# A change to a kernel

A Trainium2 kernel in raw Bass. Each change is traced through the code before it is run; then its result is given, and at the end why.

## The inputs

From the reference program:

~~~python
D_MODEL = 1024
BATCH = 1
SEQ = 512
DEPTH = 2
DEC_BATCH = 8
DEC_SEQ = 8
PAST_LEN = 2048
PAGE_SIZE = 128
N_EVEN = (DEPTH + 1) // 2
N_ODD = DEPTH // 2
RMS_EPS = 1e-6
D_A = D_MODEL // 2
POOL_WINDOWS = (2, 4, 8, 16)
POOL_GROUP = D_A // len(POOL_WINDOWS)
POOL_HIST = max(POOL_WINDOWS) - 1
H_B = 4
HD_B = 64
D_B = H_B * 2 * HD_B
Q_BLOCK = 128
D_C = D_MODEL // 2
CONV_W = 3
D_WINDOWS = ((128, 1), (512, 4), (2048, 16))
H_DG = 8
HD_D = 64
D_DG = H_DG * HD_D
D_FF = 4 * D_MODEL
D_IN_AB = D_A + 3 * D_B
D_IN_CD = 3 * D_C + 3 * len(D_WINDOWS) * D_DG
D_MIX_AB = D_A + D_B
D_MIX_CD = D_C + D_DG
kernel_name = "hybrid_pool_diffattn_shortconv_dilated_step"
_drawn_inputs = setup_inputs
def setup_inputs(seed: int = 0) -> dict:
    key = jax.random.key(seed)
    ks = jax.random.split(key, 24)
    f32 = jnp.float32
    n_pages = PAST_LEN // PAGE_SIZE
    n_pool = (DEC_BATCH * n_pages * 5) // 4
    def nrm(k, shape, scale=1.0):
        return jax.random.normal(k, shape, f32) * scale
    page_table = jax.random.permutation(ks[0], n_pool)[:DEC_BATCH * n_pages].reshape(DEC_BATCH, n_pages).astype(jnp.int32)
    d_bufs = [nrm(ks[1 + g], (N_ODD, DEC_BATCH, min(w, PAST_LEN), 2, H_DG, HD_D)) for g, (w, _) in enumerate(D_WINDOWS)]
    return {
        'x_prompt': nrm(ks[4], (BATCH, SEQ, D_MODEL)),
        'x_sample': nrm(ks[5], (DEC_BATCH, DEC_SEQ, D_MODEL)),
        'state_a_pool': nrm(ks[6], (N_EVEN, DEC_BATCH, POOL_HIST, D_A)),
        'cache_b_kv': nrm(ks[7], (N_EVEN, n_pool, PAGE_SIZE, 2, H_B, 2 * HD_B)),
        'state_c_conv': nrm(ks[8], (N_ODD, DEC_BATCH, CONV_W - 1, D_C)),
        'cache_d0_kv': d_bufs[0],
        'cache_d1_kv': d_bufs[1],
        'cache_d2_kv': d_bufs[2],
        'page_table': page_table,
        'norm_mix_g': 1.0 + nrm(ks[9], (DEPTH, D_MODEL), 0.05),
        'norm_mlp_g': 1.0 + nrm(ks[10], (DEPTH, D_MODEL), 0.05),
        'norm_out_g': 1.0 + nrm(ks[11], (D_MODEL,), 0.05),
        'w_in_ab': nrm(ks[12], (N_EVEN, D_MODEL, D_IN_AB), D_MODEL ** -0.5),
        'w_out_ab': nrm(ks[13], (N_EVEN, D_MIX_AB, D_MODEL), D_MIX_AB ** -0.5),
        'a_mix': nrm(ks[14], (N_EVEN, len(POOL_WINDOWS), POOL_GROUP, POOL_GROUP), POOL_GROUP ** -0.5),
        'a_scale': 1.0 + nrm(ks[15], (N_EVEN, D_A), 0.1),
        'b_lam': nrm(ks[16], (N_EVEN, 4, HD_B), 0.1),
        'b_subln_g': 1.0 + nrm(ks[17], (N_EVEN, 2 * HD_B), 0.05),
        'w_in_cd': nrm(ks[18], (N_ODD, D_MODEL, D_IN_CD), D_MODEL ** -0.5),
        'w_out_cd': nrm(ks[19], (N_ODD, D_MIX_CD, D_MODEL), D_MIX_CD ** -0.5),
        'c_conv_w': nrm(ks[20], (N_ODD, CONV_W, D_C), CONV_W ** -0.5),
        'w_up': nrm(ks[21], (DEPTH, D_MODEL, D_FF), D_MODEL ** -0.5),
        'w_down': nrm(ks[22], (DEPTH, D_FF, D_MODEL), D_FF ** -0.5),
    }
def setup_inputs(seed=0):
    import zlib
    import numpy as np
    out = dict(_drawn_inputs(seed))
    spreads = {}
    factors = {}
    for name, (base, spread) in spreads.items():
        noise = np.random.default_rng([zlib.crc32(name.encode()), seed]).standard_normal(out[name].shape)
        drawn = base * np.exp(spread * noise) if base else spread * noise
        out[name] = __import__('jax').numpy.asarray(drawn.astype(out[name].dtype))
    for name, factor in factors.items():
        out[name] = (out[name] * factor).astype(out[name].dtype)
    return out
~~~

## The kernel

This version passes the check below. Parts that the changes do not touch are left out, as marked.

~~~python
from contextlib import ExitStack, contextmanager
import numpy as np
import concourse.bass as bass
from concourse import mybir
F32 = mybir.dt.float32
F32R = mybir.dt.float32r
I32 = mybir.dt.int32
ALU = mybir.AluOpType
ACT = mybir.ActivationFunctionType
AX = mybir.AxisListType
ds = bass.ds
P = 128
D = 1024
KT_N = D // P
SEQ, NB, TS = 512, 8, 8
NS = NB * TS
# ... lines 17 to 23 left out
WIN, DIL = (128, 512, 2048), (1, 4, 16)
FF = 4 * D
T_AB, T_OA, T_M0 = 0, 16, 24
T_CD = T_M0 + 64
# ... lines 28 to 96 left out
def build(nc, a):
    with ExitStack() as ctx:
        sem = lambda name: ctx.enter_context(nc.semaphore(name))
# ... lines 100 to 235 left out
        vout = sem("vout")
# ... lines 237 to 258 left out
        q_zero, rtok_ready = sem("q_zero"), sem("rtok_ready")
        def tok_cols(v, g, c):
            if g == 0:
                return v[:, 128 * c:128 * c + 128]
            if g == 1:
                return v.rearrange("p (l r) -> p r l", r=4)[:, c, :]
            return v.rearrange("p (l c r) -> p c r l", c=4, r=4)[:, c, :, :]
        def proj_cols(v, g, c):
            return tok_cols(v, g if g < 2 else 0, c)
        GO = (2, 1, 0)
        items1, duos1 = [], []
        for g in GO:
            for c in range(4):
                keys = (c - 1, c) if g == 0 and c else (c,)
                heads = 4 // len(keys)
                for t0 in range(0, 4, heads):
                    for par in range(2):
                        items1.append((g, c, par, range(t0, t0 + heads), keys))
                duos1.append(len(items1) // 2)
        PAIRS1 = [range(0, duos1[3]), range(duos1[3], duos1[7]), range(duos1[7], duos1[11])]
        NB0 = 5
        STEPS = ([(2, b, tuple(range(4 * h, 4 * h + 4))) for b in range(NB) for h in range(2)]
                 + [(1, b, (0, 1, 2, 3)) for b in range(NB)] + [(0, b, (0,)) for b in range(NB)])
        N_ST = len(STEPS)
        PAGE0 = [sum(len(st[2]) for st in STEPS[:n]) for n in range(N_ST + 1)]
        PAGE_STEP = [n for n in range(N_ST) for _ in STEPS[n][2]]
        KT_A = [sum(max(1, len(st[2]) // 2) for st in STEPS[:n]) for n in range(N_ST + 1)]
        KT_D = [sum(len(st[2]) // 2 for st in STEPS[:n]) for n in range(N_ST + 1)]
        part1 = lambda n: n % 2 if n < 16 else n // 8
        staged1 = lambda n: n // 2 if n < 16 else n - 8
        last_of = lambda e: 2 * e + 1 if e < 8 else e + 8
        S1_KT, S1_SC, S1_WT, S1_OUT = (bank[4], bank[7]), bank[5], bank[6], bank[7][:, 0:P]
        T_SIDE = T_CD + 12
        def conv_tile(q):
            return "chbchb"[q // 2], 2 * (q // 6) + q % 2
        def each_sequence(engine, body):
            body(0)
            with engine.Fori(1, NB - 1) as b:
                body(b)
            body(NB - 1)
        SCORES, WEIGHTS, OUTPUT = bank[2], bank[3], bank[6][:, 0:P]
        P0_SCORES, P0_WEIGHTS, P0_OUTPUT = pp[2], bank[7], bank[7][:, 0:P]
        def chunks(i):
            return [(P * p, P, p) for p in range(4)] if i < 4 else [(0, NS, None)]
        def beside(m, first, stage, last):
            s, rest = divmod(m - first, 2)
            if rest == 0 and 0 <= s <= last:
                stage(s)
        def at_least(engine, semaphore, value):
            if not isinstance(value, int) or value > 0:
                engine.wait_ge(semaphore, value)
        def keys_beside(b, i, keys, pages):
            if i < 3:
                keys(b, i + 1, pages)
            elif i == 4 and b < NB - 1:
                keys(b + 1, 0, pages)
        def load_block(eng, kv, b, i, half):
            slot, ring, done = i % 2, (kring_v, vring_v)[kv], S0[f"{'kv'[kv]}{i % 2}{half}"]
            p0, p1 = 2 * half, 2 * half + 2
            page = [eng.value_load(pages[0:1, ds(b * 16 + (4 * i + p), 1)], min_val=0,
                                   max_val=a["cache_b_kv"].shape[1] - 1) for p in range(p0, p1)]
            if kv == 0:
                at_least(eng, S0["kt_ps"], b * 16 + (4 * (i - 2) + p1))
            else:
                at_least(eng, S0["o_ps"], b * NB0 + (i - 1 if i >= 2 else i + 3 - NB0))
            for p in range(p0, p1):
                eng.dma_start(ring[slot][:, p, :],
                              a["cache_b_kv"][0][ds(page[p - p0], 1)].rearrange("o t v h e -> (o t) v (h e)")
                              [:, kv, :]).then_inc(done, 16)
        def loaded(b, i):
            return (2 * b + 1 + i // 2) * 32
        def load_page(eng, kv, j):
            g, b, cols = STEPS[PAGE_STEP[j]]
            s_ = cols[j - PAGE0[PAGE_STEP[j]]]
            src = a[f"cache_d{g}_kv"][0][b].rearrange("(i s) v h e -> i s v (h e)", s=DIL[g])[:, s_, kv, :]
            if kv == 0:
                if j >= NK:
                    eng.wait_ge(s1_kt_ps, j - NK + 1)
                eng.dma_start(kring1[j % NK][:, :], src).then_inc(k1_loaded[j % NK], 16)
            else:
                if j >= NV:
                    eng.wait_ge(s1_o_ps, PAGE_STEP[j - NV] + 1)
                eng.dma_start(vring1[j % NV][:, :], src).then_inc(v1_loaded[j % NV], 16)
        stored = [not (T == 3 and c < 3) for T in range(4) for c in range(5)]
        V_STORES = [sum(stored[0:5 * T + 5]) for T in range(4)]
        K1_STORES = [[sum(stored[5 * t + c] for t in range(1, T + 1)) for c in range(5)] for T in range(4)]
        block = ctx.enter_context(nc.Block())
        @block.sync
        def _(sp):
            def unit(w, col, n, slot, wait=True):
                if wait:
                    sp.wait_ge(wlo_ready, 2 * n - 2)
                sp.dma_start(raw_v[slot].rearrange("p k j n -> p k (j n)"),
                             w.rearrange("(k p) n -> p k n", p=P)[:, :, ds(col, 256)]).then_inc(raw_loaded[slot], 16)
            def matrix(w, t0, n_tiles, first=0):
                if n_tiles // 4 - first == 1:
                    for s in range(2):
                        unit(w, 512 * first + 256 * s, t0 // 2 + 2 * first + s, s)
                    return
                with sp.Fori(first, n_tiles // 4) as i:
                    for s in range(2):
                        unit(w, i * 512 + 256 * s, i * 2 + t0 // 2 + s, s)
            def mlp_weights(L, t0):
                up, down = a["w_up"][L], a["w_down"][L].rearrange("(c k) n -> c k n", c=4)
                with sp.Fori(0, 4) as c:
                    with sp.Fori(0, 2) as i:
                        for s in range(2):
                            unit(up, c * 1024 + i * 512 + 256 * s, c * 8 + i * 2 + t0 // 2 + s, s)
                    with sp.Fori(0, 2) as i:
                        for s in range(2):
                            sp.wait_ge(wlo_ready, (c * 8 + i * 2 + (t0 // 2 + 4 + s)) * 2 - 2)
                            sp.dma_start(raw_v[s].rearrange("p k j n -> p k (j n)"),
                                         down[ds(c, 1), :, ds(i * 512 + 256 * s, 256)]
                                         .rearrange("o (k p) n -> p (o k) n", p=P)).then_inc(raw_loaded[s], 16)
            def cache_blocks():
                def sequence(b):
                    for i in range(4):
                        after = (b, i + 2) if i < 2 else None if isinstance(b, int) and b == NB - 1 else (b + 1, i - 2)
                        for half in range(2 if after else 0):
                            load_block(sp, 0, *after, half)
                for half in range(2):
                    load_block(sp, 0, 0, 1, half)
                each_sequence(sp, sequence)
            def store_tokens(T, out_p, out_s, g):
                k_buf = k_tok1 if T else [k_tok[j % 2] for j in range(5)]
                k_out = kout1 if T else [kout[j % 2] for j in range(5)]
                for c in range(5):
                    n = 5 * T + c
                    for kv, done in ((0, tk_done), (1, tv_done)):
                        if not stored[n]:
                            continue
                        sp.wait_ge(done, n + 1)
                        if c < 4:
                            src = k_buf[c][:, :] if kv == 0 else v_all[:, c, :]
                            v = out_p[0, 0].rearrange("t v h e -> t v (h e)")[:, kv, :]
                            if T == 0:
                                dst = v[P * c:P * c + P, :]
                            elif g == 0:
                                dst = v
# ... lines 398 to 404 stand in the diff
                            dst = v[:, v.shape[1] - TS:, kv, :]
                        sp.dma_start(dst, src).then_inc(k_out[c] if kv == 0 else vout, 16)
            w_ab, w_oa = a["w_in_ab"][0], a["w_out_ab"][0]
            def half_x(h):
                cols = slice(512 * h, 512 * h + 512)
                sp.dma_start(x_tok[:, 0:4, cols], a["x_prompt"][0].rearrange("(t p) d -> p t d", p=P)[:, :, cols]
                             ).then_inc(s_x2[h], 16)
                sp.dma_start(x_tok[0:NS, 4, cols], a["x_sample"].rearrange("b t d -> (b t) d")[:, cols]
                             ).then_inc(s_x2[h], 16)
            sp.dma_start(con[:, 0:P], a["consts"][:, 0:P]).then_inc(s_const, 16)
            half_x(0)
            sp.wait_ge(s_const, 16)
            unit(w_ab, 0, 0, 0, wait=False)
            sp.wait_ge(s_x2[0], 32)
            half_x(1)
            unit(w_ab, 256, 1, 1, wait=False)
            sp.dma_start(con[:, P:NC_], a["consts"][:, P:NC_]).then_inc(s_rest, 16)
            sp.dma_start(lam_in[:, :], a["b_lam"][0].rearrange("a d -> (a d)").partition_broadcast(P)).then_inc(s_lam, 16)
            sp.dma_start(hist_tok[0:120, :], a["state_a_pool"][0].rearrange("b t c -> (b t) c")).then_inc(s_hist, 16)
            sp.dma_start(a_mix[:, :].rearrange("p (g d) -> p g d", g=4),
                         a["a_mix"][0].rearrange("g c d -> c g d")).then_inc(s_hist, 16)
            sp.dma_start(pages[0:1, :], a["page_table"].rearrange("(o b) n -> o (b n)", o=1)).then_inc(s_page, 16)
            sp.wait_ge(s_page, 16)
            load_block(sp, 0, 0, 0, 0)
            load_block(sp, 0, 0, 0, 1)
            matrix(w_ab, T_AB, 16, first=1)
            unit(w_oa, 0, T_OA // 2, 0)
            unit(w_oa, 256, T_OA // 2 + 1, 1)
            sp.wait_ge(rows_done, 1)
            sp.dma_start(a["new_pool_prompt"][0, 0], e2[0][49:64, :]).then_inc(rows_out, 16)
            sp.dma_start(a["new_pool_sample"][0][:, 7:15, :], e2[0][NS:P, :]).then_inc(rows_out, 16)
            store_tokens(0, a["new_bkv_prompt"], a["new_bkv_sample"], 0)
            sp.wait_ge(tile_done, T_AB + 16)
            cache_blocks()
            unit(w_oa, 512, T_OA // 2 + 2, 0)
            unit(w_oa, 768, T_OA // 2 + 3, 1)
            mlp_weights(0, T_M0)
            w_cd, w_oc = a["w_in_cd"][0], a["w_out_cd"][0]
            def cd_unit(n):
                if n < 18:
                    unit(w_cd, 1536 + 1536 * GO[n // 6] + 256 * (n % 6), T_CD // 2 + n, n % 2)
                elif n < 24:
                    unit(w_cd, (512, 1024, 0, 768, 1280, 256)[n - 18], T_CD // 2 + n, n % 2)
                else:
                    unit(w_oc, 256 * (n - 24), T_CD // 2 + n, n % 2)
            cd_unit(0)
            cd_unit(1)
            sp.wait_ge(b_ready, 8 + 32)
            sp.dma_start(conv_tok[0:16, :], a["state_c_conv"][0].rearrange("b t c -> (b t) c")).then_inc(s_hist, 16)
            sp.wait_ge(tile_done, T_CD)
            for j in range(NK):
                load_page(sp, 0, j)
            for j in range(NV):
                load_page(sp, 1, j)
            sp.wait_ge(a_ready, 24)
            sp.wait_ge(xsq_ready, 16)
            sp.dma_start(a["x_spill"], x[:, :]).then_inc(x_spilled, 16)
            for n in range(2, 8):
                cd_unit(n)
            store_tokens(1, a["new_d2_prompt"], a["new_d2_sample"], 2)
            for i in range(36):
                if i % 2 == 0:
                    cd_unit(8 + i // 2)
                if 3 <= i < N_ST + 3:
                    for j in range(PAGE0[i - 3] + NV, min(PAGE0[i - 2] + NV, PAGE0[N_ST])):
                        load_page(sp, 1, j)
                if i < N_ST:
                    for j in range(PAGE0[i] + NK, min(PAGE0[i + 1] + NK, PAGE0[N_ST])):
                        load_page(sp, 0, j)
                if i == 11:
                    store_tokens(2, a["new_d1_prompt"], a["new_d1_sample"], 1)
                if i == 23:
                    store_tokens(3, a["new_d0_prompt"], a["new_d0_sample"], 0)
            sp.wait_ge(x_spilled, 16)
            sp.wait_ge(cb_ps, 19)
            sp.wait_ge(kout1[4], 16 * K1_STORES[3][4])
            sp.dma_start(x[:, :], a["x_spill"]).then_inc(x_spilled, 16)
            sp.wait_ge(cb_done, 20)
            sp.dma_start(a["new_conv_prompt"][0, 0], conv_rows[NS - 2:NS, :]).then_inc(rows_out, 16)
            for j in range(2):
# ... lines 485 to 496 left out
            sp.wait_ge(vout, 16 * V_STORES[3])
# ... lines 498 to 502 left out
        def _(pe):
# ... lines 504 to 546 left out
            def token_major(T, k_tiles, v_tiles, g):
                for c in range(5):
                    for kv, (ps, done) in enumerate(((tk_ps, tk_done), (tv_ps, tv_done))):
                        bk = bank[4 + c % 2 + 2 * kv]
                        if c >= 2:
                            pe.wait_ge(done, 5 * T + c - 1)
                        rows = P if c < 4 else NS
                        for i in range(4):
                            tile = (k_tiles, v_tiles)[kv][:, i, :]
                            src = proj_cols(tile[:, 0:SEQ], g, c) if c < 4 else tile[:, SEQ:N]
                            last = pe.transpose(bk[0:rows, P * i:P * i + P], src, ident)
# ... lines 558 to 733 left out
            def tile(T, beside_k=None):
                s = T % 2
                pe.wait_ge(wlo_ready, T + 1)
                pe.wait_ge(acc_free, T + 1)
                for k in range(KT_N):
                    if T == T_CD:
# ... lines 740 to 941 left out
            def row_sums(src, bk):
                for t in range(5):
                    rows = P if t < 4 else NS
                    pe.matmul(bk[0:rows, t:t + 1], src[:, P * t:P * t + rows], ones[:, 0:1], start=True, stop=True)
                pe.matmul(bk[NS:P, 4:5], src[:, SEQ:N], ones[:, 0:1], start=True, stop=True).then_inc(ms_ready, 1)
# ... lines 947 to 956 left out
        def _(dve):
# ... lines 958 to 991 left out
            def to_proj(group0=0):
                def evac(G, i, q):
                    dst = proj[:, ds(i * (4 * N) + (4 * group0 + q) * N, N)].rearrange("p (h c) -> p h c", h=2)
                    dve.tensor_tensor(dst, acc_h[q % 2], r_h, ALU.mult).then_inc(acc_free, 1)
# ... lines 996 to 1038 left out
            def token_major(T, g, parts=range(5)):
                for c in parts:
                    dve.wait_ge(tv_ps, 5 * T + c + 1)
                    if c == 0 and T:
                        dve.wait_ge(vout, 16 * V_STORES[T - 1])
                    dst, rows = (v_all[:, c, :], P) if c < 4 else (v_s[0:NS, g, :], NS)
                    dve.tensor_copy(dst, bank[6 + c % 2][0:rows, :]).then_inc(tv_done, 1)
# ... lines 1046 to 1218 left out
            def project(gi, q, dst, acc_, r):
                if q < 4:
                    return dve.scalar_tensor_tensor(out=dst, in0=acc_, scalar=0.125, in1=r, op0=ALU.mult, op1=ALU.mult)
                return dve.tensor_tensor(dst, acc_, r, ALU.mult)
            def evac_streams(q):
                L0 = NH // 16
                dst = dst_tile(0, q)
                dp = dst[:, 0:SEQ].rearrange("p (r l) -> p r l", r=16)
# ... lines 1227 to 1230 left out
                project(0, q, dst[:, SEQ:N], a1[:, SEQ - NH:NH], rnorm[:, SEQ:N]).then_inc(acc_free, 1)
# ... lines 1232 to 1270 left out
            def group_output(d, bk):
# ... lines 1272 to 1274 left out
                dst = (o.rearrange("p i (l r) -> p r i l", r=4)[:, c, :, :] if GO[gi] == 1
                       else o[:, :, P * c:P * c + P])
                dve.tensor_copy(dst, bk.rearrange("p (i n) -> p i n", i=4)).then_inc(p1_o, 1)
# ... lines 1278 to 1332 left out
            def statistics(n, g):
                dve.wait_ge(cb_ps, 3 * n + g + 1)
                src, dst = bank[4][0:8, :].rearrange("p (c n) -> p c n", c=4), (nm, sm)[n][g][0:8, :]
                for c in range(4):
                    s_ = src[:, c, :]
                    if g == 2:
                        s_ = s_.rearrange("p (r l) -> p r l", r=4)
                    last = dve.tensor_copy(tok_cols(dst, g, c), s_)
# ... lines 1341 to 1372 left out
            def lo(k, src):
                dve.tensor_tensor(blk[:, k, :], src, bhk[:, k, :].bitcast(F32), ALU.subtract).then_inc(b_ready, 1)
# ... lines 1375 to 1429 left out
            for gi in range(4):
                for q in range(12):
                    T = T_CD + 12 * gi + q
                    if gi:
                        side(12 * (gi - 1) + q)
                    dve.wait_ge(tile_done, T + 1)
# ... lines 1436 to 1450 left out
                    split_lo((T + 2) // 4, (T + 2) % 4)
# ... lines 1452 to 1472 left out
        def _(act):
# ... lines 1474 to 1529 left out
            def token_major(T, parts=range(5)):
                for c in parts:
                    act.wait_ge(tk_ps, 5 * T + c + 1)
                    if T == 0 and c >= 2:
                        act.wait_ge(kout[c % 2], 16 * (c // 2))
                    if T > 1 and c == 4:
                        act.wait_ge(kout1[4], 16 * K1_STORES[T - 1][4])
                    rows = P if c < 4 else NS
                    act.activation((k_tok1[c] if T else k_tok[c % 2])[0:rows, :], bank[4 + c % 2][0:rows, :],
# ... lines 1539 to 1701 left out
            def hi(k, src):
                act.activation(bhk[:, k, :], src, ACT.Copy).then_inc(bhi_ready, 1)
# ... lines 1704 to 1728 left out
            for gi in range(4):
                for q in range(12):
                    T = T_CD + 12 * gi + q
                    if gi:
                        side(12 * (gi - 1) + q)
                    act.wait_ge(tile_done, T + 1)
                    split_hi((T + 2) // 4, (T + 2) % 4)
# ... lines 1736 to 1754 left out
        def _(pool):
# ... lines 1756 to 1759 left out
            def sum_squares(f, n=KT_N):
                for k in range(n):
                    pool.wait_ge(xsq_ready, 8 * f + k - 7)
                    src = zbuf[:, N * (k % 2):N * (k % 2) + N]
                    if k == 0:
                        pool.wait_ge(ms_ready, f)
                        pool.tensor_copy(sqsum[:, :], src).then_inc(sqs_done, 1)
                    else:
                        pool.wait_ge(sqs_done, 8 * f + k - 8)
                        pool.tensor_tensor(sqsum[:, :], sqsum[:, :], src, ALU.add).then_inc(sqs_done, 1)
# ... lines 1770 to 1805 left out
            def copy(dst, src):
                pool.dma_start(dst, src).then_inc(outs[3], 16)
# ... lines 1808 to 1845 left out
            def piece(g, b, row, rows, cut):
                dst, src = kept(g)
                f = lambda v, r: (v[ds(b, 1), ds(r, rows), :].rearrange("o t f -> (o t f)")
                                  .rearrange("(p q) -> p q", q=cut))
                copy(f(dst, row), f(src, row + TS))
# ... lines 1851 to 1895 left out
            for b in range(0, NB, 4):
                pool.wait_ge(tile_done, T_M1 + 25 + b // 2)
                dst, src = kept(0)
                copy(dst[b:b + 4, 0:WIN[0] - TS, :], src[b:b + 4, TS:WIN[0], :])
# ... lines 1900 to 1923 left out
~~~

## The check

Each version is built for the chip and then run in the instruction-level simulator with its race detector on. The run must end, and the outputs must be finite and agree with the reference within bounds. A version can fail by a data race, a semaphore race, a deadlock, NaN or inf, wrong values, a read of memory that it has not written, or a refusal by the build. The simulator fills memory that was never written with NaN and refuses most reads of bytes that still belong to an earlier tile.

## Change 1, to the kernel above

~~~diff
--- before.py
+++ after.py
@@ -398,7 +398,8 @@
                             elif g == 1:
                                 dst = v.rearrange("(l r) f -> r l f", r=4)[c]
                             else:
-                                dst = v.rearrange("(l c r) f -> c r l f", c=4, r=4)[c]
+                                dst = v.rearrange("(l c r) f -> c l r f", c=4, r=4)[c]
+                                src = src.rearrange("(r l) f -> l r f", r=4)
                         else:
                             src = k_buf[c][0:NS, :] if kv == 0 else v_s[0:NS, g, :]
                             v = out_s[0].rearrange("b t v h e -> b t v (h e)")
~~~

### Trace

1. The diff has one hunk, in `store_tokens`, in the `else` arm reached for `c < 4`, `T != 0`, `g == 2`. Two lines change. The DRAM destination view goes from `-> c r l f` to `-> c l r f`. The SBUF source gets a new view `src.rearrange("(r l) f -> l r f", r=4)`. The buffers touched are `k_tok1[c]` and `v_all[:, c, :]` as sources and `a["new_d2_prompt"]` as destination. No semaphore, count, PSUM bank or allocation is altered.

2. Which calls reach it? `store_tokens(1, a["new_d2_prompt"], a["new_d2_sample"], 2)` does, with T=1, g=2. `store_tokens(2, ..., 1)` and `store_tokens(3, ..., 0)` take the other arms, and `store_tokens(0, ..., 0)` takes `if T == 0`. So eight DMAs change: c=0..3, each for kv=0 and kv=1. The c=4 pair goes through the outer `else`, which sets its own `src`.

3. Does the pairing of tokens still hold? `proj_cols` for g=2 calls `tok_cols(v, 0, c)`, that is, columns 128c..128c+127. `evac_streams` lays a tile out as `"p (r l) -> p r l", r=16`, with 32 values of l per stream. The transpose therefore puts stream 4c+r, position l on partition 32r+l, which is token 16l+4c+r. The old destination walks r, then l, and matches partitions 0..127. The new pair walks l, then r: element (l=0, r=1) is token 4c+1 and should come from partition 32. Middle element (l=16, r=2) is token 256+4c+2 from partition 80, and the last (31,3) is token 496+4c+3 from partition 127. As algebra the pairing is right, and both sides have shape [32, 4, 512].

4. Is the order of events unchanged? `sp.wait_ge(done, n + 1)` still precedes both stores. With n=5..8 the waits are for 6..9. Each store still ends in `.then_inc(k_out[c] if kv == 0 else vout, 16)`, and `act.wait_ge(kout1[4], ...)` and `dve.wait_ge(vout, 16 * V_STORES[T - 1])` see the same totals. V_STORES[0]=5 and V_STORES[1]=10 stay as they were, because `stored` is untouched. Nothing is lost in the semaphores.

5. Is the new SBUF operand one that a DMA can address? Before, `src` was [128 partitions, 512]: dim 0 steps one partition, and the inner dimension stays in the row. After, dim 0 is l, with a step of one partition and count 32. Dim 1 is r, with a step of 32 partitions and count 4. Dim 2 is f. The Trainium skill's page on DMA bandwidth and descriptors says that an SBUF-side pattern whose non-leading dimension steps whole partitions builds and runs but mis-addresses: the partition comes from dim 0 alone, and later steps are applied inside that partition's row. Its exemption is for a destination walked through a shape register; this is a plain source.

6. Follow kv=1, c=0. The source is `v_all[:, 0, :]`. The row holds at least four chunks of 512 fp32, since c runs over 0..3: at least 8192 bytes. A step of 32 rows inside one partition is at least 262144 bytes, while the skill's SBUF page gives 224 KiB (229376 bytes) active per partition. So r=1 is already past the end of the partition for every l, and r=2, 3 lie further out. Only r=0, partitions 0..31, reads the intended bytes. Partitions 32..127 are never reached.

7. Follow kv=0, c=0, which is issued first. `k_tok1[0]` has a row of at least 512 fp32, 2048 bytes, so r=1 is at least 65536 bytes on, r=2 at least 131072 and r=3 at least 196608. Its base and pitch are among the lines left out, so whether r=1 hits another tensor or unwritten bytes cannot be read off here. In any case the access runs past the end of the tensor's own row into whatever is allocated there.

8. Could the build refuse it first? The skill says that the back end rejects only the plain transposed form of this mistake. This view still has three dimensions with contiguous f, and it is a transposed partition walk, so a refusal is possible but not established. Flat indexing, partition times row, would instead give the values of step 3; that would pass, but it is not how the chip addresses SBUF.

9. Weighing up: token pairing, waits and counts all hold, so no deadlock or semaphore race is expected. The fault is the partition split in a non-leading source dimension. The earliest consequence is the T=1 key store reading beyond its tensor, and the value store is beyond the partition with certainty under the chip's addressing. A build refusal ranks next, wrong values after it. The forecast is an out-of-bounds or foreign-memory read.

Verdict before the run: it reads memory that it has not written, or goes out of bounds (chance of passing: 30 in 100).

### Result

The version was refused by the build.

~~~text
AssertionError: Cannot rearrange SBTensorHandle or PSumTensorHandle across different partitions
  line 1922, in kernel: build(nc, aps)
  line 346, in build: @block.sync
  line 465, in _: store_tokens(1, a["new_d2_prompt"], a["new_d2_sample"], 2)
  line 402, in store_tokens: src = src.rearrange("(r l) f -> l r f", r=4)
~~~

## Trying a fix

Step 5 found it: the refused line 402, reached from line 465, makes partition-stepping r a later dimension. The repair must keep dim 0 on partitions, one piece per r. A separate semaphore counts three pieces; the fourth starts after them, so `vout` and `kout1` totals stand.

~~~diff
--- before.py
+++ after.py
@@ -235,4 +235,5 @@
         kout1 = [sem(f"kout1{c}") for c in range(5)]
         vout = sem("vout")
+        d2_part = sem("d2_part")
         q_scaled, qs_saved = sem("q_scaled"), sem("qs_saved")
         hist_ps, hist_done, rows_ps, rows_done, rows_out = (sem(n) for n in
@@ -400,5 +401,8 @@
                             else:
                                 dst = v.rearrange("(l c r) f -> c l r f", c=4, r=4)[c]
-                                src = src.rearrange("(r l) f -> l r f", r=4)
+                                for r in range(3):
+                                    sp.dma_start(dst[:, r, :], src[32 * r:32 * r + 32, :]).then_inc(d2_part, 16)
+                                sp.wait_ge(d2_part, 48 * (2 * c + kv + 1))
+                                dst, src = dst[:, 3, :], src[96:P, :]
                         else:
                             src = k_buf[c][0:NS, :] if kv == 0 else v_s[0:NS, g, :]
~~~

Each piece pairs 32 consecutive partitions with the destination tokens 16l+4c+r, so no view crosses partitions. The `d2_part` waits run 48, 96, up to 384 and count every piece issued so far that raises `d2_part`. The last piece alone raises the old semaphore, after the others landed. One more semaphore is taken, and the number already in use is partly left out; slicing these views is the other small risk. A pass is likely. Chance of passing: 89 in 100.

The patched version passed the check.

The run confirms that partition blocks kept in dim 0 build, and that the old totals still suffice; the patched version was not run on a chip. The patch cures the fault for the check and keeps the `c l r f` view. It adds more order than needed: `sp` waits on `d2_part` in each of the eight stores, which gives up the overlap of the fourth piece and of later issues with the first three. No other printed place needs mending.

## Why change 1 failed

The deciding rule comes from the message: the builder will not rearrange an SBUF or PSUM handle across partitions. It applies this while Python evaluates the view, before `sp.dma_start(dst, src)` is reached, so no address or token order is tested. Before the change the source kept its 128 partitions whole in dim 0, and the regrouping of tokens was done on the DRAM view `v`, which the rule does not touch.

On a chip. The build refuses this version, so no program exists and nothing reaches a chip.

The trace in hindsight. Step 5 found the right line and the right property, but took from the skill's DMA page that such a pattern "builds and runs". Step 8 then asked about a refusal and set it aside: "so a refusal is possible but not established". It weighed only what the back end rejects and never asked whether `rearrange` on an SBUF handle may split dim 0 at all. Here the builder stops the form earlier than that page has it, inside `rearrange`.

The printed code gave a hint: SBUF views such as `raw_v[slot].rearrange("p k j n -> p k (j n)")` keep `p` whole and first, and token regrouping in the stores is done on the DRAM `v`. Step 9 therefore ranked the out-of-bounds read above the refusal, though a build check comes before any run. Steps 6 and 7 compute addresses for a DMA that was never created; their arithmetic holds. The checks of pairing and counts in steps 3 and 4 also hold, and the patched version relies on both.

To carry over. When a change adds a `rearrange` to an SBUF or PSUM handle in raw Bass (`SBTensorHandle` or `PSumTensorHandle`), check whether the pattern rearranges across partitions, as this one does by splitting dim 0 and moving one part behind the other: the builder refuses that as it evaluates the line. Settle this before working out what the addresses would hit.
